# A change to a kernel

A Trainium2 kernel in raw Bass. Each change is traced through the code before it is run; then its result is given, and at the end why.

## The inputs

From the reference program:

~~~python
D_MODEL = 1024
BATCH = 1
SEQ = 256
DEPTH = 1
DEC_BATCH = 8
DEC_SEQ = 8
PAST_LEN = 2048
PAGE_SIZE = 128
MIX_WIDTH = D_MODEL
RET_WIDTH = MIX_WIDTH // 2
RET_HEADS = 4
RET_HEAD_DIM = RET_WIDTH // RET_HEADS
MLSTM_WIDTH = MIX_WIDTH - RET_WIDTH
MLSTM_HEADS = 4
MLSTM_HEAD_DIM = MLSTM_WIDTH // MLSTM_HEADS
CONV_WIDTH = 4
CHUNK = 128
ROPE_BASE = 10000.0
N_EXPERTS = 32
TOP_K = 4
D_FF = D_MODEL
SWIGLU_LIMIT = 7.0
SWIGLU_ALPHA = 1.702
EXPERT_BLOCK = 128
N_MOD = 6
EPS = 1e-6
PROJ_SIZES = (RET_WIDTH, RET_WIDTH, RET_WIDTH, RET_WIDTH, 2 * MLSTM_WIDTH, MLSTM_WIDTH, MLSTM_WIDTH, MLSTM_HEADS, MLSTM_HEADS)
PROJ_COLS = sum(PROJ_SIZES)
kernel_name = 'hybrid_retention_mlstm_moe_step'
_drawn_inputs = setup_inputs
def setup_inputs(seed: int = 0) -> dict:
    key = jax.random.key(seed)
    ks = iter(jax.random.split(key, 32))
    f32 = jnp.float32
    def nrm(shape, scale):
        return jax.random.normal(next(ks), shape, f32) * scale
    return {
        'x_prompt': nrm((BATCH, SEQ, D_MODEL), 1.0),
        'x_sample': nrm((DEC_BATCH, DEC_SEQ, D_MODEL), 1.0),
        'c_prompt': nrm((BATCH, D_MODEL), 1.0),
        'c_sample': nrm((DEC_BATCH, D_MODEL), 1.0),
        'state_ret': nrm((DEPTH, DEC_BATCH, RET_HEADS, RET_HEAD_DIM, RET_HEAD_DIM), 0.5),
        'state_mlstm_c': nrm((DEPTH, DEC_BATCH, MLSTM_HEADS, MLSTM_HEAD_DIM, MLSTM_HEAD_DIM), 0.5),
        'state_mlstm_n': nrm((DEPTH, DEC_BATCH, MLSTM_HEADS, MLSTM_HEAD_DIM), 0.5),
        'state_mlstm_m': nrm((DEPTH, DEC_BATCH, MLSTM_HEADS), 1.0),
        'state_conv': nrm((DEPTH, DEC_BATCH, CONV_WIDTH - 1, 2 * MLSTM_WIDTH), 1.0),
        'w_mod': nrm((DEPTH, D_MODEL, N_MOD * D_MODEL), 0.5 * D_MODEL ** -0.5),
        'b_mod': nrm((DEPTH, N_MOD * D_MODEL), 0.02),
        'g_mix': 1.0 + nrm((DEPTH, D_MODEL), 0.02),
        'g_ffn': 1.0 + nrm((DEPTH, D_MODEL), 0.02),
        'w_in': nrm((DEPTH, D_MODEL, PROJ_COLS), D_MODEL ** -0.5),
        'b_igate': nrm((DEPTH, MLSTM_HEADS), 0.1),
        'b_fgate': jnp.linspace(3.0, 6.0, MLSTM_HEADS, dtype=f32)[None, :] + nrm((DEPTH, MLSTM_HEADS), 0.1),
        'w_conv': nrm((DEPTH, CONV_WIDTH, 2 * MLSTM_WIDTH), CONV_WIDTH ** -0.5),
        'b_conv': nrm((DEPTH, 2 * MLSTM_WIDTH), 0.02),
        'g_ret': 1.0 + nrm((DEPTH, RET_HEADS, RET_HEAD_DIM), 0.02),
        'g_mlstm': 1.0 + nrm((DEPTH, MLSTM_HEADS, MLSTM_HEAD_DIM), 0.02),
        'w_out': nrm((DEPTH, MIX_WIDTH, D_MODEL), MIX_WIDTH ** -0.5),
        'w_router': nrm((DEPTH, D_MODEL, N_EXPERTS), D_MODEL ** -0.5),
        'b_router': nrm((DEPTH, N_EXPERTS), 0.01),
        'w_up': nrm((DEPTH, N_EXPERTS, D_MODEL, 2 * D_FF), D_MODEL ** -0.5),
        'b_up': nrm((DEPTH, N_EXPERTS, 2 * D_FF), 0.02),
        'w_down': nrm((DEPTH, N_EXPERTS, D_FF, D_MODEL), D_FF ** -0.5),
        'b_down': nrm((DEPTH, N_EXPERTS, D_MODEL), 0.02),
        'g_final': 1.0 + nrm((D_MODEL,), 0.02),
    }
def setup_inputs(seed=0):
    import zlib
    import numpy as np
    out = dict(_drawn_inputs(seed))
    spreads = {}
    factors = {'g_ffn': 3.414,
     'g_ret': 7.69,
     'g_mlstm': 8.0,
     'b_router': 5.831,
     'b_up': 8.0,
     'b_down': 33.583,
     'g_final': 9.349}
    for name, (base, spread) in spreads.items():
        noise = np.random.default_rng([zlib.crc32(name.encode()), seed]).standard_normal(out[name].shape)
        drawn = base * np.exp(spread * noise) if base else spread * noise
        out[name] = __import__('jax').numpy.asarray(drawn.astype(out[name].dtype))
    for name, factor in factors.items():
        out[name] = (out[name] * factor).astype(out[name].dtype)
    return out
~~~

## The kernel

This version passes the check below. Parts that the changes do not touch are left out, as marked.

~~~python
import numpy as np
import concourse.bass as bass
from concourse import mybir
from contextlib import ExitStack
D = 1024
KD = D // 128
SEQ, NSEQ, TS = 256, 8, 8
NTOK = SEQ + NSEQ * TS
NT = 3
ROWS = [128, 128, 64]
H = 4
HD = 128
NE = 32
# ... lines 14 to 17 left out
BIG_BLOCK = 128
SIZES = (32, 64, 96, 128)
ROUNDS = -(-NTOK // BIG_BLOCK)
SLOT = 4096
def log_gamma():
    return np.log1p(-np.exp2(-5.0 - np.arange(H, dtype=np.float32))).astype(np.float32)
def constant_tables():
# ... lines 25 to 53 left out
    t["slots"] = np.tile(np.arange(1, ROUNDS * 128 + 1, dtype=f), (128, 1))
# ... lines 55 to 57 left out
def gate_selectors():
    s = np.zeros((128, 4, NTOK), np.float32)
    cond = np.concatenate([np.zeros(SEQ, int), 1 + np.arange(NSEQ * TS) // TS])
    for t in range(4):
        s[32 * t + cond, t, np.arange(NTOK)] = 1
    return s.reshape(128, 4 * NTOK)
def build(nc, a):
    F32, BF, I32, U32 = mybir.dt.float32, mybir.dt.bfloat16, mybir.dt.int32, mybir.dt.uint32
    ALU, ACT, AX = mybir.AluOpType, mybir.ActivationFunctionType, mybir.AxisListType
    X = AX.X
# ... lines 68 to 70 left out
    with ctx:
        WORDS = 53200
        mem = ctx.enter_context(nc.sbuf_tensor("mem", [128, WORDS], F32))
        psum = ctx.enter_context(nc.psum_tensor("psum", [128, 8, 512], F32))
        def at(off, *shape):
            n = int(np.prod(shape))
            assert off + n <= WORDS, (off, shape)
            v = mem[:, off:off + n]
            if len(shape) == 1:
                return v
            names = "abcd"[:len(shape)]
            return v.rearrange(f"p ({' '.join(names)}) -> p {' '.join(names)}",
                               **{k: s for k, s in zip(names, shape)})
        def at_bf(off, *shape):
            n = int(np.prod(shape))
            v = mem[:, off:off + n // 2].bitcast(BF)
# ... lines 87 to 93 left out
        def load_chunk(eng, n):
            return eng.dma_start(at(n % 4 * SLOT, SLOT), chunk_source(CH[n])).then_inc(loaded[n % 4], 16)
        cursor = [6 * SLOT]
        def take(n):
            o = cursor[0]
            cursor[0] += n
            assert cursor[0] <= WORDS, cursor[0]
            return o
        const_off = {}
        C0 = cursor[0]
        for k, v in tabs.items():
            const_off[k] = take(v.shape[1])
        CW = cursor[0] - C0
# ... lines 107 to 111 left out
        cT_off = take(KD * 32)
        cT = at(cT_off, KD, 32)
        P = at_bf(cT_off, NT, 128); bsel = at_bf(cT_off + 192, 128)
        parT = at(take(KD * 32), KD, 32)
        coefA_off = take(KD * 9)
        coefA = at(coefA_off, KD, 9)
        tri_bf = at_bf(coefA_off, 128)
        coefF = at(take(KD * 9), KD, 9)
        stat = at(take(160), 160)
        gt = {k: at(take(NT * H), NT, H) for k in
              ("ipre", "fpre", "fabs", "b", "g", "M", "mt", "mprev", "wint", "expm", "wk", "btot", "mlast")}
        igf = at(take(16), 16)
        m0all = at(take(32), NSEQ, H)
        m0tok = at(take(4), 4)
        cdec = at(take(64), 2, 32)
        nT = at(take(64), 2, 32)
        wg_off = take(KD * 8)
        wg = at(wg_off, KD, 8)
        ones_bf = at_bf(wg_off, 128)
        wr = at(take(KD * NE), KD, NE)
        selS = at(take(4 * 64), 4, 64)
        pos = at(take(NT * 33), NT, 33)
# ... lines 134 to 142 stand in the diff
        idx8 = mem[:, cursor[0]:cursor[0] + 24].bitcast(U32).rearrange("p (t k) -> p t k", t=NT)
        take(24)
        idxf = at(take(24), NT, 8)
        nmax = at(take(4), 4)
        logit = at(take(96), NT, 32)
        pexp = at(take(96), NT, 32)
        ss = at(take(12), 12)
        halves = at(take(4), 4)
        rs = at(take(8), 8)
        B0 = cursor[0]
        o = B0
        hT = at(o, KD, NTOK)
# ... lines 155 to 157 left out
        Pg = at(o + 1024, NT, 128); G = at(o + 1408, NTOK)
        o += KD * NTOK
        modr = at(o, 12, 128)
        yd = at(o, 2, 512)
        gateA_p = at(o, D); gateA_s = at(o + D, 512)
        o += 1536
        modT = at(o, 48, 9); o += 432
        rk = at(o, NT, 512); rv = at(o + 1536, NT, 512); yfin = at(o, NT, D); prow = at(o + 1536, D)
        acc = yfin; o += 3072
        mo = at(o, NT, 512); rg = at(o + 1536, NT, 512); xin = at(o, NT, D)
        h2p = at_bf(o, 3, NT, D); o += 3072
        rq = at(o, NT, 512); crow = at(o, D); o += 1536
        gateF_p = at(o, D); gateF_s = at(o + D, D)
        gnorm = at(o + 2 * D, 512)
# ... lines 172 to 174 left out
        qkT = at(o, KD, NTOK); o += KD * NTOK
        rT = at(o, KD, NTOK); xnT = rT; o += KD * NTOK
        x2 = at(o5, NT, D)
        lgT = at(o5 + 6144, NTOK)
        bias = at(o5 + 3072, 768)
# ... lines 180 to 186 stand in the diff
        tmpA = at(o, H, 128); o += 512
        assert o <= WORDS, o
        o = 4 * SLOT
        S0_near = at(o, 2, NSEQ, HD + 1); brow = at(o, 512); selP = at(o + 1536, 4, 128)
        o += 2 * NSEQ * (HD + 1)
        QM = at(o, 2, NSEQ, 72); QMF = at(o, 2, 576); o += 1152
        vmask0 = at(o, NSEQ, HD); convrow = at(o, D); lgTm = at(o, NTOK); o += 1024
# ... lines 194 to 198 left out
        nrow = at(o, 128); o += 128
        mlS = at(o, H, NSEQ); o += 32
        assert o <= 6 * SLOT, o
        def vmask(i):
            return vmask0 if i % 2 == 0 else at(2 * SLOT + 6 * NSEQ * (HD + 1), NSEQ, HD)
# ... lines 204 to 209 stand in the diff
        def tmpA_v(n):
            return tmpA.rearrange("p h j -> p (h j)")[0:n, 0:H * n]
        sems = {}
        def S(name):
# ... lines 214 to 221 stand in the diff
        piece_done = [S(f"piece{c}_done") for c in range(PIECES)]
        def piece_slot(c, *shape):
            return at(c * SLOT // 2, *shape)
        def by_size(eng, count, f):
            if count is None:
                f(SIZES[3])
                return
            with eng.If(count <= SIZES[1]):
                with eng.If(count <= SIZES[0]):
                    f(SIZES[0])
                with eng.Else():
                    f(SIZES[1])
                eng.nop()
            with eng.Else():
                with eng.If(count <= SIZES[2]):
                    f(SIZES[2])
                with eng.Else():
                    f(SIZES[3])
                eng.nop()
        def flat(bank0, n):
            return psum[:, bank0:bank0 + -(-n // 512), :].rearrange("p b n -> p (b n)")[:, 0:n]
        def rows_of(t):
            return flat(2 if t < 2 else 6, D)
        def chained(eng, name):
            n = [0]
            def step(ins):
                n[0] += 1
                ins.then_inc(S(name), 1)
                eng.wait_ge(S(name), n[0])
            return step
        COL = {"rq": 0, "rk": 512, "rv": 1024, "rg": 1536, "mqk0": 2048, "mqk1": 2560, "mv": 3072, "mo": 3584}
# ... lines 253 to 259 stand in the diff
            if name.startswith("out"):
                return a["out_chunks"][int(name[3:])]
            return a["in_chunks"][COL[name] // 512]
        BANKS = 6
# ... lines 264 to 282 left out
        Q = {n: q for q, n in enumerate(OUTS)}
        NQ = len(OUTS)
        GROUPS = [(0, 0), (1, 0), (0, 1), (1, 1), (0, 2), (1, 2)]
        def tok(t):
            return slice(128 * t, 128 * t + ROWS[t])
        block = ctx.enter_context(nc.Block())
        @block.sync
        def _(sp):
            sp.dma_start(crow[0:1, :], a["c_prompt"]).then_inc(S("c_in"), 16)
            sp.dma_start(crow[1:9, :], a["c_sample"]).then_inc(S("c_in"), 16)
            sp.dma_start(ident, a["tables"][:, 0:128]).then_inc(S("tables_in"), 16)
            for n in range(NCH):
                if n == 6:
                    sp.dma_start(at(C0 + 128, CW - 128), a["tables"][:, 128:CW]).then_inc(S("more_tables_in"), 16)
                    selectors = a["selectors"].rearrange("p (u t) -> p u t", u=4)
                    sp.dma_start(selP, selectors[:, :, 0:128]).then_inc(S("sel_in"), 16)
                    sp.dma_start(selS, selectors[:, :, SEQ:NTOK]).then_inc(S("sel_in"), 16)
                    sp.dma_start(wg.rearrange("p k n -> p (k n)"), a["gate_cols"]).then_inc(S("small_in"), 16)
                    sp.dma_start(wr.rearrange("p k n -> p (k n)"), a["router_rows"]).then_inc(S("small_in"), 16)
                    sp.dma_start(igf[:, 0:4], a["b_igate"][0].partition_broadcast(128)).then_inc(S("small_in"), 16)
                    sp.dma_start(igf[:, 4:8], a["b_fgate"][0].partition_broadcast(128)).then_inc(S("small_in"), 16)
                    sp.dma_start(brout, a["b_router"][0].partition_broadcast(128)).then_inc(S("small_in"), 16)
                    sp.dma_start(m0all[:, :, :], a["state_mlstm_m"][0].partition_broadcast(128)).then_inc(S("small_in"), 16)
                    sp.dma_start(m0tok[0:NSEQ * TS, :], a["state_mlstm_m"][0].unsqueeze(1).to_broadcast([NSEQ, TS, H]))\
                        .then_inc(S("small_in"), 16)
                if n >= 4:
                    sp.wait_ge(used[n % 4], n // 4)
                load_chunk(sp, n)
            def load_state(i):
                src = a["state_mlstm_c"] if i >= H else a["state_ret"]
                sp.dma_start(S0(i)[:, :, 0:HD], src[0][:, i % H].rearrange("b d e -> d b e"))\
                    .then_inc(S(f"S0_in{i}"), 16)
            for c in (2, 3):
                sp.wait_ge(used[c], USES[c])
            for i in range(2, 2 * H):
                load_state(i)
            sp.wait_ge(S("projected"), Q["gateA_s"] + 1)
            load_state(0)
            load_state(1)
            def expert_piece(e, c):
                if c < UP:
                    src = a["w_up"][0][e, 128 * c:128 * c + 128, :]
                    dst = piece_slot(c, 2 * D)
                else:
                    src = a["w_down"][0][e, 256 * (c - UP):256 * (c - UP) + 256, :].rearrange("(p h) n -> p h n", h=2)
                    dst = piece_slot(c, 2, D)
                sp.dma_start(dst, src).then_inc(piece_in[c], 16)
            for i in range(2 * H):
                sp.wait_ge(S("carriedS"), i + 1)
                dst = a["c_s"] if i >= H else a["ret_s"]
                sp.dma_start(dst[0][:, i % H].rearrange("b d e -> d b e"), S0(i)[:, :, 0:HD]).then_inc(S("S0_out"), 16)
            sp.wait_ge(S("S0_out"), 16 * 2 * H)
            for c in (2, 3, 4, 5, 0, 1):
                if c < 4:
                    sp.wait_ge(used[c], USES[c])
                elif c == 5:
                    sp.wait_ge(S("y_ready"), len(GROUPS))
                    sp.wait_ge(S("state_out"), 16 * STORES)
                expert_piece(0, 2 * c)
                expert_piece(0, 2 * c + 1)
            with sp.Fori(1, NE) as e:
                for c in range(PIECES):
# ... lines 345 to 351 stand in the diff
                        for c in range(PIECES):
                            sp.wait_ge(piece_done[c], r * NE + e)
# ... lines 354 to 360 stand in the diff
            def bank_free(q):
                if q >= BANKS:
                    pe.wait_ge(S("evacuated"), q - BANKS + 1)
            def take_chunk(n):
                pe.wait_ge(loaded[n % 4], 16 * (n // 4 + 1))
# ... lines 366 to 371 left out
            def mod_rows(name, n):
# ... lines 373 to 379 left out
                last.then_inc(used[n % 4], 1)
# ... lines 381 to 405 left out
            def gate_rows():
# ... lines 407 to 416 left out
                for n in range(2):
                    name = f"gateF_s{n}"
# ... lines 419 to 436 left out
            def turn_input(k):
                q = Q[f"xnT{k}"]
                bank_free(q)
                for t in range(NT):
                    last = pe.transpose(psum[:, q % BANKS, tok(t)], xin[0:ROWS[t], t, 128 * k:128 * k + 128],
# ... lines 442 to 467 left out
            for n in range(4, 20):
# ... lines 469 to 475 left out
                if name.startswith("mqk"):
                    for m in range(4):
# ... lines 478 to 484 left out
                        if m == 3:
                            last.then_inc(used[n % 4], 1)
                            pe.wait_ge(used[n % 4], n // 4 + 1)
                            pe.nop().then_inc(S("projected"), 1)
                        else:
                            last.then_inc(S("projected"), 1)
                else:
                    for t in range(NT):
# ... lines 493 to 503 left out
                        if t == 2:
                            last.then_inc(used[n % 4], 1)
                            pe.wait_ge(used[n % 4], n // 4 + 1)
                            pe.nop().then_inc(S("projected"), 1)
# ... lines 508 to 659 left out
            def turn_normed(t):
# ... lines 661 to 664 left out
                for k in range(KD):
                    last = pe.transpose(flat(0, D)[:, 128 * k:128 * k + n], yfin[0:n, t, 128 * k:128 * k + 128],
                                        ident[0:n, 0:n])
                last.then_inc(S("xn2_turned"), 1)
            def route_tile(t):
# ... lines 670 to 672 left out
                for k in range(KD):
                    last = pe.matmul(psum[0:32, 4, tok(t)], wr[:, k, :], hT[:, k, tok(t)],
                                     start=(k == 0), stop=(k == KD - 1))
                last.then_inc(S("routerT"), 1)
            def turn_logits(t):
# ... lines 678 to 681 left out
                pe.transpose(psum[0:n, 5, 32 * t:32 * t + 32], lgT[0:32, tok(t)], ident[0:32, 0:32])\
                    .then_inc(S("logits"), 1)
            def turn_rows(t):
# ... lines 685 to 690 left out
                for k in range(KD):
                    last = pe.transpose(rows_of(t)[0:ROWS[t], 128 * k:128 * k + 128], hT[:, k, tok(t)], ident)
# ... lines 693 to 722 left out
            pe.nop().then_inc(used[0], 1)
            out_product(2, 1)
            pe.wait_ge(S("outproj"), 6)
            pe.nop().then_inc(used[1], 1)
# ... lines 727 to 749 left out
            def gather(i, count):
# ... lines 751 to 759 left out
                if count is None:
                    products(128)
                    return
                with pe.If(count <= 64):
# ... lines 764 to 766 left out
            def up_products(slots, weights):
                if slots in (32, 96):
                    w = weights.rearrange("p (l n) -> p l n", l=2)
                    return [(psum[32 * q:32 * q + 32, g, :], slice(32 * g, 32 * g + 32), w[:, :, 256 * q:256 * q + 256])
                            for g in range(slots // 32) for q in range(4)]
                if slots == 64:
                    return [(psum[64 * q:64 * q + 64, lin, :], slice(0, 64),
# ... lines 774 to 780 stand in the diff
                        last = pe.matmul(out, xg[:, c, cols], moving, start=(c == 0), stop=False)
                    last.then_inc(piece_done[c], 1)
                pe.wait_ge(S("bsel_ready"), it + 1)
                for out, cols, moving in up_products(slots, bparts[:, 0:2 * D]):
                    last = pe.matmul(out, bsel[:, cols], moving, start=False, stop=True)
                last.then_inc(S("up_done"), 1)
            def turn_activations(it, slots):
                pe.wait_ge(S("act_ready"), it + 1)
                for j in range(KD * slots // 128):
                    last = pe.transpose(flat(0, D)[:, 128 * j:128 * j + 128],
# ... lines 791 to 793 left out
            def down(it, slots):
                tiles = 1 if slots == 96 else 128 // slots
                pieces = KD // tiles
                for u in range(2):
                    pe.matmul(psum[0:slots, 6 + u, :], bsel[:, 0:slots],
                              bparts[:, 2 * D + 512 * u:2 * D + 512 * u + 512], start=True, stop=False)
                pe.wait_ge(S("actT_ready"), it + 1)
                last = [None] * DOWN
                for j in range(pieces):
                    for u in range(2):
                        for q in range(tiles):
# ... lines 805 to 811 left out
                            if last[c] is None:
                                pe.wait_ge(piece_in[UP + c], 16 * (it + 1))
                            last[c] = pe.matmul(psum[slots * q:slots * q + slots, 6 + u, :], turned,
                                                piece_slot(UP + c, 2, D)[:, piece % 2, 512 * u:512 * u + 512],
                                                start=(j == 0 and q > 0), stop=(j == pieces - 1))
                for c in range(DOWN):
                    last[c].then_inc(piece_done[UP + c], 1)
            def scatter(it, t):
                for u in range(2):
                    out = psum[:, 2 + 2 * t + u, :] if t < 2 else psum[64 * u:64 * u + 64, 3, :]
                    last = pe.matmul(out, G[:, tok(t)], yd[:, u, :], start=True, stop=True)
# ... lines 823 to 832 stand in the diff
                pe.wait_ge(S("lin_clipped"), it + 1)
                scatter(it, 0)
                pe.wait_ge(S("xg_ready"), ig + 2)
                scatter(it, 1)
                by_size(pe, count, lambda slots: turn_activations(it, slots))
                pe.wait_ge(S("Pg_ready"), it + 1)
                pe.wait_ge(S("added"), 3 * it + 2)
                for t in range(NT):
                    n = ROWS[t]
                    last = pe.transpose(psum[:, 2, tok(t)], Pg[0:n, t, :], ident[0:n, 0:n])
                last.then_inc(S("Pg_turned"), 1)
                scatter(it, 2)
# ... lines 845 to 863 stand in the diff
                    with pe.Fori(0, NE) as e:
                        expert(r, e, r * NE + e, None, None)
                last_scatter(NE * ROUNDS)
            with pe.Else():
                last_scatter(NE)
        @block.scalar
        def _(act):
# ... lines 871 to 873 left out
            for dst, src in ((prow[0:4, :], a["w_conv"][0]), (prow[4:5, :], a["b_conv"]),
                             (prow[5:6, :], a["g_mix"]), (prow[6:7, :], a["g_ffn"]),
                             (prow[7:31, :], a["state_conv"][0].rearrange("b j n -> (b j) n"))):
                act.dma_start(dst, src).then_inc(S("params_in"), 16)
# ... lines 878 to 882 left out
            def evac(name, pairs):
                act.wait_ge(S("projected"), Q[name] + 1)
                for dst, src in pairs[:-1]:
                    act.copy(dst, src)
# ... lines 887 to 897 left out
            junk = at(o5, D)
            for t in range(NT):
                if t:
                    act.wait_ge(S("squares"), t)
                act.activation(junk[0:ROWS[t], :], xin[0:ROWS[t], t, :], ACT.Square,
                               accum_out=ss[0:ROWS[t], t:t + 1]).then_inc(S("squares"), 1)
            def evac_input(k):
                evac(f"xnT{k}", [(xnT[:, k, :], psum[:, bq(f"xnT{k}"), 0:NTOK])])
# ... lines 906 to 933 left out
            for n in range(4, 20):
# ... lines 935 to 937 left out
                elif name.startswith("mqk"):
                    for m in range(4):
                        k = 4 * int(name[3:]) + m
                        p = psum[:, bq(f"{name}_{m}"), :]
                        evac(f"{name}_{m}", [(xpp[:, k, 3:], p[:, 0:SEQ]),
                                             (xps[:, k, :, 3:], p[:, SEQ:NTOK].rearrange("p (b t) -> p b t", b=NSEQ))])
                else:
                    for t in range(NT):
                        b = bq(f"{name}_{t}")
                        if name == "mv":
                            def dst(n_, c0, c1):
                                return vaug[0:n_, t, c0 // 128:c1 // 128, 0:128]
                        else:
                            def dst(n_, c0, c1):
                                return DST[name][0:n_, t, c0:c1]
                        if t < 2:
# ... lines 954 to 956 left out
                            evac(f"{name}_{t}", [(dst(128, 0, 512), src)])
                        else:
                            pairs = []
                            for u in range(2):
# ... lines 961 to 963 left out
                                pairs.append((dst(64, 256 * u, 256 * u + 256), src))
                            evac(f"{name}_{t}", pairs)
                if name == "mqk1":
                    evac("gates", [(lgTm[0:8, :], psum[0:8, bq("gates"), 0:NTOK])])
# ... lines 968 to 1021 left out
            act.dma_start(x2[:, 0:2, :], a["x_prompt"][0].rearrange("(t p) d -> p t d", p=128)).then_inc(S("x2_in"), 16)
            act.dma_start(x2[0:64, 2, :], a["x_sample"].rearrange("b t d -> (b t) d")).then_inc(S("x2_in"), 16)
# ... lines 1024 to 1029 left out
            for k in range(KD):
                act.wait_ge(S("proj2"), k + 1)
                act.copy(hT[:, k, :], psum[:, k % 6, 0:NTOK]).then_inc(S("evac2"), 1)
            def square_half(t, u):
                i = 2 * t + u
                act.wait_ge(S("residual"), i + 1)
                act.wait_ge(S("squares"), 3 + i)
                act.activation(li[0:ROWS[t], u, :], x2[0:ROWS[t], t, 512 * u:512 * u + 512], ACT.Square,
                               accum_out=ss[0:ROWS[t], 3 + i:4 + i]).then_inc(S("squares"), 1)
            def copy_logits(t):
                act.wait_ge(S("routerT"), t + 1)
                act.copy(lgT[0:32, tok(t)], psum[0:32, 4, tok(t)]).then_inc(S("lgT_ready"), 1)
# ... lines 1042 to 1070 left out
            def copy_gathered(i, count):
                def copy(slots):
                    act.wait_ge(S("gathered"), i + 1)
                    act.copy(xg[:, :, 0:slots], flat(4, D).rearrange("p (k s) -> p k s", k=KD)[:, :, 0:slots])\
                       .then_inc(S("xg_ready"), 1)
                if count is None:
                    copy(128)
                    return
                with act.If(count <= 64):
# ... lines 1080 to 1082 left out
            def expert(r, e, it, count, count_next):
                ig = r * (NE + 1) + e
                def sigmoid(slots):
                    n = 8 * slots
                    act.wait_ge(S("gate_ready"), it + 1)
                    act.activation(sg.rearrange("p u n -> p (u n)")[:, 0:n], gt_.rearrange("p u n -> p (u n)")[:, 0:n],
                                   ACT.Sigmoid, scale=1.702).then_inc(S("sig_ready"), 1)
                def turned(slots):
                    n = 8 * slots
                    act.wait_ge(S("act_turned"), it + 1)
                    if slots == 96:
                        by_piece = actT.rearrange("p j s -> p (j s)")[:, 0:n] \
                            .rearrange("p (q h g s) -> p h g q s", q=4, h=2, g=3)
                        by_turn = flat(0, n).rearrange("p (g h q s) -> p h g q s", g=3, h=2, q=4)
# ... lines 1097 to 1099 left out
                    act.copy(actT.rearrange("p j s -> p (j s)")[:, 0:n], flat(0, n)).then_inc(S("actT_ready"), 1)
                by_size(act, count, sigmoid)
                copy_gathered(ig + 1, count_next)
                by_size(act, count, turned)
                act.wait_ge(S("Pg_turned"), it + 1)
                act.wait_ge(S("scattered"), 3 * it + 3)
                act.copy(G, psum[:, 2, 0:NTOK]).then_inc(S("G_ready"), 1)
                for c in range(UP, PIECES):
                    act.wait_ge(piece_done[c], it + 1)
                act.copy(yd.rearrange("p u n -> p (u n)"), flat(6, D)).then_inc(S("y_copied"), 1)
            act.wait_ge(S("P_zero"), 1)
            act.wait_ge(S("yd_zero"), 1)
            act.nop().then_inc(S("G_ready"), 1)
            act.nop().then_inc(S("y_copied"), 1)
            copy_gathered(0, None)
            act.wait_ge(S("counts_ready"), 1)
            with act.Fori(0, NE) as e:
# ... lines 1117 to 1123 stand in the diff
                    with act.Fori(0, NE) as e:
                        expert(r, e, r * NE + e, None, None)
# ... lines 1126 to 1141 stand in the diff
        def _(pool):
            step = chained(pool, "pool_step")
            pool.memset(cT, 0.0)
            pool.memset(halves, -0.5)
            pool.memset(ss, 1.0)
# ... lines 1147 to 1154 left out
            def rstd(out, src, scale):
                step(pool.tensor_scalar(out, src, scale, EPS, ALU.mult, ALU.add))
                return pool.tensor_tensor(out, out, halves[0:out.shape[0], 0:out.shape[1]], ALU.pow)
            pool.wait_ge(S("squares"), 3)
            rstd(rs[:, 0:3], ss[:, 0:3], 1.0 / D).then_inc(S("rstd_ready"), 1)
# ... lines 1160 to 1187 left out
            def mask_queries(i):
                q = (qkT if i >= H else rT)[:, i % H, SEQ:NTOK].rearrange("p (b t) -> p b t", b=NSEQ)
# ... lines 1190 to 1238 left out
            def row_rstd(t):
                pool.wait_ge(S("squares"), 5 + 2 * t)
                n = ROWS[t]
                r = rs[0:n, t:t + 1]
                step(pool.tensor_scalar(r, ss[0:n, 3 + 2 * t:4 + 2 * t], ss[0:n, 4 + 2 * t:5 + 2 * t], 1.0 / D,
                                        ALU.add, ALU.mult))
                step(pool.tensor_scalar(r, r, EPS, None, ALU.add))
# ... lines 1246 to 1250 left out
            pool.memset(G, 0.0)
            pool.wait_ge(S("residual"), 6)
            pool.memset(yd, 0.0).then_inc(S("yd_zero"), 1)
            def expert(r, e, it):
                pool.wait_ge(piece_done[UP], it + 1)
                pick_bias(e + 1)
# ... lines 1257 to 1276 stand in the diff
        def _(dve):
            step = chained(dve, "dve_step")
            TT, TSC, STT = dve.tensor_tensor, dve.tensor_scalar, dve.scalar_tensor_tensor
            dve.wait_ge(S("rstd_ready"), 1)
            for t in range(NT):
                TSC(xin[0:ROWS[t], t, :], xin[0:ROWS[t], t, :], rs[0:ROWS[t], t:t + 1], None, ALU.mult)\
                    .then_inc(S("xn_ready"), 1)
            def modulate():
                step(STT(coefA, modT[:, 8:16, :], 1.0, parT[:, :, 5:6].to_broadcast([128, KD, 9]), ALU.add, ALU.mult))
                def seqs(v):
                    return v[:, :, SEQ:NTOK].rearrange("p k (b t) -> p k b t", b=NSEQ)
                def cols(v):
                    return v.unsqueeze(3).to_broadcast([128, KD, NSEQ, TS])
                step(TT(seqs(hT), seqs(xnT), cols(coefA[:, :, 1:9]), ALU.mult))
                shift = cols(modT[:, 0:8, 1:9])
                for k in range(KD):
                    TT(seqs(hT)[:, k], seqs(hT)[:, k], shift[:, k], ALU.add)
                    TSC(hT[:, k, 0:SEQ], xnT[:, k, 0:SEQ], coefA[:, k, 0:1], modT[:, k, 0:1], ALU.mult, ALU.add)\
# ... lines 1295 to 1299 left out
            for j in range(4):
                for k in range(KD):
                    wj = parT[:, k, j:j + 1]
                    outs = (qkT[:, k, 0:SEQ], qkT[:, k, SEQ:NTOK].rearrange("p (b t) -> p b t", b=NSEQ))
                    ins = (xpp[:, k, j:j + SEQ], xps[:, k, :, j:j + TS])
                    for y, x in zip(outs, ins):
                        if j == 0:
                            last = TSC(y, x, wj, parT[:, k, 4:5], ALU.mult, ALU.add)
                        else:
                            last = STT(y, x, wj, y, ALU.mult, ALU.add)
# ... lines 1310 to 1316 left out
            for m, (name, z) in enumerate((("rq", rq), ("rk", rk))):
                for t in range(NT):
# ... lines 1319 to 1328 left out
                    last = TT(v[:, :, 1, :], ta[0:n, :, 1, :], tb[0:n, :, 1, :], ALU.add)
# ... lines 1330 to 1335 left out
            TT(gt["ipre"], gtok[:, :, 0:4], igf[:, 0:4].unsqueeze(1).to_broadcast([128, NT, H]), ALU.add)
            step(TT(gt["fpre"], gtok[:, :, 4:8], igf[:, 4:8].unsqueeze(1).to_broadcast([128, NT, H]), ALU.add))
            STT(gt["fabs"], gt["fpre"], -1.0, gt["fpre"], ALU.mult, ALU.max).then_inc(S("fabs_ready"), 1)
            dve.wait_ge(S("fexp"), 1)
            TSC(gt["fabs"], gt["fabs"], 1.0, None, ALU.add).then_inc(S("fabs_ready"), 1)
# ... lines 1341 to 1351 left out
            for t in range(NT):
# ... lines 1353 to 1355 left out
                if t == 1:
                    TT(gt["mprev"][:, 1, :], gt["mlast"][:, 0, :], gt["btot"][:, 0, :], ALU.add)
# ... lines 1358 to 1363 left out
                step(TT(tbv, psum[0:n, 6, 0:H * n].rearrange("p (h j) -> p h j", h=H),
                        mask[0:n, 0:n].unsqueeze(1).to_broadcast([n, H, n]), ALU.add))
                step(dve.reduce_max(M_[0:n, t, :], tbv, X))
                step(TT(M_[0:n, t, :], M_[0:n, t, :], gt["mprev"][0:n, t, :], ALU.max))
                TT(gt["mt"][0:n, t, :], b_[0:n, t, :], M_[0:n, t, :], ALU.add)
# ... lines 1369 to 1451 left out
            def combine(g):
# ... lines 1453 to 1459 left out
                else:
# ... lines 1461 to 1464 left out
                    TT(cv, cv, pair_view(1, n, w), ALU.add).then_inc(S("combined"), 1)
# ... lines 1466 to 1517 left out
            def residual(t, u):
                n = ROWS[t]
                dve.wait_ge(S("outproj"), 2 * t + u + 1)
                cols = slice(512 * u, 512 * u + 512)
# ... lines 1522 to 1529 left out
                TT(xs, xs, gated, ALU.add).then_inc(S("residual"), 1)
            def normalise(t):
                n = ROWS[t]
                dve.wait_ge(S("rstd_ready"), 2 + t)
                TSC(yfin[0:n, t, :], x2[0:n, t, :], rs[0:n, t:t + 1], None, ALU.mult).then_inc(S("xn2_ready"), 1)
            def modulate_tile(t):
# ... lines 1536 to 1545 left out
                def cols(v):
                    return v.unsqueeze(3).to_broadcast([128, KD, NSEQ, TS])
                dst = seqs(hT[:, :, SEQ:NTOK])
                step(TT(dst, seqs(src[:, :, 0:64]), cols(coefF[:, :, 1:9]), ALU.mult))
                TT(dst, dst, cols(modT[:, 24:32, 1:9]), ALU.add).then_inc(S("h2_ready"), 1)
# ... lines 1551 to 1558 left out
            def choose(t):
                n = ROWS[t]
                dve.wait_ge(S("logits"), t + 1)
                TT(logit[0:n, t, :], psum[0:n, 5, 32 * t:32 * t + 32], brout[0:n, :], ALU.add)\
# ... lines 1563 to 1573 left out
                for k in range(4):
                    if k == 0:
                        last = TSC(route[0:n, t, :], K("eidx")[0:n, :], idxf[0:n, t, 0:1], None, ALU.is_equal)
                    else:
                        last = STT(route[0:n, t, :], K("eidx")[0:n, :], idxf[0:n, t, k:k + 1], route[0:n, t, :],
                                   ALU.is_equal, ALU.add)
# ... lines 1580 to 1618 left out
            def expert(r, e, it, count):
                ig = r * (NE + 1) + e
                one_hot(r, e + 1, ig + 1)
                def weighted(slots):
                    first = r * 128 if isinstance(r, int) else None
                    sl = K("slots")[:, bass.ds(r * 128, 128)] if first is None else K("slots")[:, first:first + slots]
                    for t in range(NT):
                        n = ROWS[t]
                        last = TSC(Pg[0:n, t, :].rearrange("p (q s) -> p q s", s=slots),
                                   sl[0:n, :].unsqueeze(1).to_broadcast([n, 128 // slots, slots]),
                                   pos[0:n, t, bass.ds(e, 1)], gate[0:n, t, bass.ds(e, 1)], ALU.is_equal, ALU.mult)
                    last.then_inc(S("Pg_ready"), 1)
                def swiglu(slots):
                    n = 8 * slots
                    g_, s_, l_ = (v.rearrange("p u n -> p (u n)")[:, 0:n] for v in (gt_, sg, li))
                    gate_in = flat(0, n)
                    lin_in = psum[:, 0, 256:512] if slots == 32 else flat(slots // 64, n)
# ... lines 1636 to 1644 left out
                    STT(l_, l_, 1.0, g_, ALU.add, ALU.mult).then_inc(S("lin_gated"), 1)
                    dve.wait_ge(S("lin_gated"), it + 1)
                    dve.wait_ge(S("sig_ready"), it + 1)
                    TT(g_, l_, s_, ALU.mult).then_inc(S("act_ready"), 1)
                by_size(dve, count, lambda slots: weighted(128 if slots == 96 else slots))
                by_size(dve, count, swiglu)
                add_scattered(it)
            def add_scattered(it):
                for t in range(NT):
                    dve.wait_ge(S("scattered"), 3 * it + t + 1)
                    v = acc[:, t, :] if t < 2 else acc[:, 2, 0:512]
                    src = flat((2, 4, 3)[t], D if t < 2 else 512)
                    TT(v, v, src, ALU.add).then_inc(S("added"), 1)
# ... lines 1658 to 1688 stand in the diff
                step(TT(pexp[0:n, t, :], pexp[0:n, t, :], route[0:n, t, :], ALU.mult))
                step(dve.reduce_sum(nmax[0:n, t:t + 1], pexp[0:n, t, :], X))
                step(dve.reciprocal(nmax[0:n, t:t + 1], nmax[0:n, t:t + 1]))
# ... lines 1692 to 1703 stand in the diff
                    with dve.Fori(0, NE) as e:
                        expert(r, e, r * NE + e, None)
                finish(NE * ROUNDS)
# ... lines 1707 to 1715 stand in the diff
         ("ret_p", (1, 1, H, HD, HD)), ("c_p", (1, 1, H, HD, HD)), ("n_p", (1, 1, H, HD)), ("m_p", (1, 1, H)),
         ("conv_p", (1, 1, 3, D)),
         ("ret_s", (1, NSEQ, H, HD, HD)), ("c_s", (1, NSEQ, H, HD, HD)), ("n_s", (1, NSEQ, H, HD)),
         ("m_s", (1, NSEQ, H)), ("conv_s", (1, NSEQ, 3, D))]
def kernel(**inputs):
# ... lines 1721 to 1736 left out
    give("in_chunks", chunks(w_in[:, 0:4 * D]))
    give("out_chunks", chunks(np.asarray(inputs["w_out"])[0]))
    give("gate_cols", w_in[:, 4 * D:4 * D + 8].reshape(KD, 128, 8).transpose(1, 0, 2).reshape(128, KD * 8))
# ... lines 1740 to 1747 left out
~~~

## The check

Each version is built for the chip and then run in the instruction-level simulator with its race detector on. The run must end, and the outputs must be finite and agree with the reference within bounds. A version can fail by a data race, a semaphore race, a deadlock, NaN or inf, wrong values, a read of memory that it has not written, or a refusal by the build. The simulator fills memory that was never written with NaN and refuses most reads of bytes that still belong to an earlier tile.

## Change 1, to the kernel above

~~~diff
--- before.py
+++ after.py
@@ -134,9 +134,9 @@
         gate = at(take(NT * 33), NT, 33)
         route = at_bf(take(NT * NE // 2), NT, NE)
         brout = at(take(NE), NE)
-        counts = at(take(33), 33)
-        counts_i = mem[:, cursor[0]:cursor[0] + 33].bitcast(I32)
-        take(33)
+        counts = at(take(34), 34)
+        counts_i = mem[:, cursor[0]:cursor[0] + 34].bitcast(I32)
+        take(34)
         hr = at(take(4), 4)
         mv2 = at(take(8), H, 2)
         top8 = at(take(24), NT, 8)
@@ -180,7 +180,7 @@
         bias_parts = at_bf(o5 + 3840, 3, 768)
         gt_ = at(o5 + 3072, 2, 512); sg = at(o5 + 4096, 2, 512); li = at(o5 + 5120, 2, 512)
         actT = at(o5 + 6144, KD, 128); bparts = at_bf(o5 + 7168, 3 * D)
-        gfin = li
+        gfin = li; yd_gated = sg
         assert o5 + 7168 + 1536 <= WORDS, o5 + 8704
         vaug = at(o, NT, H, HD + 1); o += NT * H * (HD + 1)
         Wm = at(o, NT, H, 128); o += 1536
@@ -204,6 +204,7 @@
         def S0(i):
             return S0_near[:, i] if i < 2 else at(2 * SLOT + (i - 2) * NSEQ * (HD + 1), NSEQ, HD + 1)
         SMALL, STORES = 7, 6
+        LAST_ORDER = (2, 0, 1)
         SPLIT = [(0, 0), (1, 0), (0, 1), (2, 0), (1, 1), (0, 2), (2, 1), (1, 2), (2, 2)]
         def square_view(v, n):
             return v.rearrange("p h j -> p (h j)")[0:n, 0:H * n].rearrange("p (h j) -> p h j", h=H)
@@ -214,8 +215,8 @@
             if name not in sems:
                 sems[name] = ctx.enter_context(nc.semaphore(name))
             return sems[name]
-        loaded = [S(f"slot{c}_loaded") for c in range(6)]
-        used = [S(f"slot{c}_used") for c in range(6)]
+        loaded = [S(f"slot{c}_loaded") for c in range(4)]
+        used = [S(f"slot{c}_used") for c in range(4)]
         UP, DOWN = 8, 4
         PIECES = UP + DOWN
         piece_in = [S(f"piece{c}_in") for c in range(PIECES)]
@@ -253,7 +254,7 @@
         CH = (["mod0", "mod1", "mod2", "mod3", "mqk0", "mod4", "mqk1", "mod5", "rq", "mod6", "rk", "mod7",
                "mv", "mod8", "rv", "mod9", "mod10", "mod11", "mo", "rg", "out0", "out1"])
         NCH = len(CH)
-        USES = [len(range(c, NCH, 4)) if c < 4 else 0 for c in range(6)]
+        USES = [len(range(c, NCH, 4)) for c in range(4)]
         def chunk_source(name):
             if name.startswith("mod"):
                 return a["mod_chunks"][int(name[3:])]
@@ -345,7 +346,7 @@
                     sp.wait_ge(piece_done[c], e)
                     expert_piece(e, c)
             sp.wait_ge(S("counts_ready"), 1)
-            most = sp.value_load(counts_i[0:1, NE:NE + 1], min_val=0, max_val=NTOK)
+            most = sp.value_load(counts_i[0:1, NE + 1:NE + 2], min_val=0, max_val=NTOK)
             with sp.If(most > BIG_BLOCK):
                 with sp.Fori(1, ROUNDS) as r:
                     with sp.Fori(0, NE) as e:
@@ -354,7 +355,11 @@
                             expert_piece(e, c)
             with sp.Else():
                 sp.nop()
-            sp.wait_ge(S("y_out"), 16 * 2)
+            for i, t in enumerate(LAST_ORDER):
+                sp.wait_ge(S("y_final"), i + 1)
+                dst = a["y_prompt"][0][128 * t:128 * t + 128] if t < 2 else a["y_sample"].rearrange("b t d -> (b t) d")
+                sp.dma_start(dst, x2[0:ROWS[t], t, :]).then_inc(S("y_out"), 16)
+            sp.wait_ge(S("y_out"), 16 * 3)
             sp.wait_ge(S("state_out"), 16 * STORES)
         @block.tensor
         def _(pe):
@@ -774,7 +779,10 @@
                              weights[:, D * lin + 512 * q:D * lin + 512 * q + 512])
                             for lin in range(2) for q in range(2)]
                 return [(psum[:, b, :], slice(0, 128), weights[:, 512 * b:512 * b + 512]) for b in range(4)]
-            def up(it, slots):
+            def up(ig, it, slots):
+                pe.wait_ge(S("G_ready"), it + 1)
+                pe.wait_ge(S("added"), 3 * it + 1)
+                pe.wait_ge(S("xg_ready"), ig + 1)
                 for c in range(UP):
                     pe.wait_ge(piece_in[c], 16 * (it + 1))
                     for out, cols, moving in up_products(slots, piece_slot(c, 2 * D)):
@@ -823,10 +831,7 @@
                 last.then_inc(S("scattered"), 1)
             def expert(r, e, it, count, count_next):
                 ig = r * (NE + 1) + e
-                pe.wait_ge(S("xg_ready"), ig + 1)
-                pe.wait_ge(S("G_ready"), it + 1)
-                pe.wait_ge(S("added"), 3 * it + 1)
-                by_size(pe, count, lambda slots: up(it, slots))
+                by_size(pe, count, lambda slots: up(ig, it, slots))
                 gather(ig + 1, count_next)
                 pe.wait_ge(S("y_copied"), it + 1)
                 pe.wait_ge(S("gate_ready"), it + 1)
@@ -845,19 +850,23 @@
                 by_size(pe, count, lambda slots: down(it, slots))
             def last_scatter(its):
                 pe.wait_ge(S("G_ready"), its + 1)
+                pe.wait_ge(S("added"), 3 * its + 1)
                 pe.wait_ge(S("y_copied"), its + 1)
-                pe.wait_ge(S("added"), 3 * its + 1)
-                for t in range(NT):
-                    if t == 2:
-                        pe.wait_ge(S("added"), 3 * its + 2)
-                    scatter(its, t)
+                for u in range(2):
+                    last = pe.matmul(psum[64 * u:64 * u + 64, 0, :], G[:, tok(2)], yd[:, u, :], start=True, stop=True)
+                last.then_inc(S("last_scattered"), 1)
+                pe.wait_ge(S("y_gated"), 1)
+                for t in range(2):
+                    for u in range(2):
+                        last = pe.matmul(psum[:, 2 + 2 * t + u, :], G[:, tok(t)], yd_gated[:, u, :], start=True, stop=True)
+                    last.then_inc(S("last_scattered"), 1)
             gather_first()
             pe.wait_ge(S("counts_ready"), 1)
             with pe.Fori(0, NE) as e:
                 count = pe.value_load(counts_i[0:1, bass.ds(e, 1)], min_val=0, max_val=NTOK)
                 count_next = pe.value_load(counts_i[0:1, bass.ds(e + 1, 1)], min_val=0, max_val=NTOK)
                 expert(0, e, e, count, count_next)
-            most = pe.value_load(counts_i[0:1, NE:NE + 1], min_val=0, max_val=NTOK)
+            most = pe.value_load(counts_i[0:1, NE + 1:NE + 2], min_val=0, max_val=NTOK)
             with pe.If(most > BIG_BLOCK):
                 with pe.Fori(1, ROUNDS) as r:
                     gather(r * (NE + 1), None)
@@ -1117,7 +1126,7 @@
                 count = act.value_load(counts_i[0:1, bass.ds(e, 1)], min_val=0, max_val=NTOK)
                 count_next = act.value_load(counts_i[0:1, bass.ds(e + 1, 1)], min_val=0, max_val=NTOK)
                 expert(0, e, e, count, count_next)
-            most = act.value_load(counts_i[0:1, NE:NE + 1], min_val=0, max_val=NTOK)
+            most = act.value_load(counts_i[0:1, NE + 1:NE + 2], min_val=0, max_val=NTOK)
             with act.If(most > BIG_BLOCK):
                 with act.Fori(1, ROUNDS) as r:
                     copy_gathered(r * (NE + 1), None)
@@ -1126,16 +1135,12 @@
             with act.Else():
                 act.nop()
             act.dma_start(gfin.rearrange("p u n -> p (u n)"), a["g_final"].partition_broadcast(128)).then_inc(S("gfin_in"), 16)
-            for t in range(NT):
-                act.wait_ge(S("x3_ready"), t + 1)
-                act.wait_ge(S("squares"), 9 + t)
+            for i, t in enumerate(LAST_ORDER):
+                act.wait_ge(S("x3_ready"), i + 1)
+                act.wait_ge(S("squares"), 9 + i)
                 act.activation(gt_.rearrange("p u n -> p (u n)")[0:ROWS[t], :], x2[0:ROWS[t], t, :], ACT.Square,
                                accum_out=ss[0:ROWS[t], t:t + 1]).then_inc(S("squares"), 1)
-            act.wait_ge(S("y_final"), 2)
-            act.dma_start(a["y_prompt"][0].rearrange("(t p) d -> p t d", p=128), x2[:, 0:2, :]).then_inc(S("y_out"), 16)
-            act.wait_ge(S("y_final"), 3)
-            act.dma_start(a["y_sample"].rearrange("b t d -> (b t) d"), x2[0:64, 2, :]).then_inc(S("y_out"), 16)
-            act.wait_ge(S("y_out"), 32)
+            act.wait_ge(S("y_out"), 48)
             act.wait_ge(S("state_out"), 16 * STORES)
             act.wait_ge(S("conv_out"), 32)
         @block.gpsimd
@@ -1257,20 +1262,31 @@
             def pick_bias(e):
                 col = bass.ds(e, 1) if not isinstance(e, int) else slice(e, e + 1)
                 pool.tensor_copy(bsel, K("biasrow")[:, col].to_broadcast([128, 128])).then_inc(S("bsel_ready"), 1)
+            def add_samples(its, picks):
+                end_step = chained(pool, "pool_end_step")
+                pool.wait_ge(S("bsel_ready"), picks)
+                pool.wait_ge(S("added"), 3 * its + 1)
+                end_step(pool.tensor_copy(acc[0:64, 2, 512:D], acc[64:128, 2, 0:512]))
+                end_step(pool.tensor_tensor(acc[0:64, 2, :], acc[0:64, 2, :], gateF_s[0:64, :], ALU.mult))
+                pool.tensor_tensor(x2[0:64, 2, :], x2[0:64, 2, :], acc[0:64, 2, :], ALU.add).then_inc(S("samples_added"), 1)
             pool.wait_ge(S("bparts_in"), 16 * 12)
             pick_bias(0)
-            with pool.Fori(0, NE) as e:
+            with pool.Fori(0, NE - 1) as e:
                 expert(0, e, e)
             pool.wait_ge(S("counts_ready"), 1)
-            most = pool.value_load(counts_i[0:1, NE:NE + 1], min_val=0, max_val=NTOK)
+            most = pool.value_load(counts_i[0:1, NE + 1:NE + 2], min_val=0, max_val=NTOK)
             with pool.If(most > BIG_BLOCK):
+                pool.wait_ge(piece_done[UP], NE)
+                pick_bias(0)
                 with pool.Fori(1, ROUNDS) as r:
                     with pool.Fori(0, NE) as e:
                         expert(r, e, r * NE + e)
+                add_samples(NE * ROUNDS, NE * ROUNDS + 1)
             with pool.Else():
-                pool.nop()
-            for t in range(NT):
-                pool.wait_ge(S("squares"), 10 + t)
+                add_samples(NE, NE)
+            pool.wait_ge(S("samples_added"), 1)
+            for i, t in enumerate(LAST_ORDER):
+                pool.wait_ge(S("squares"), 10 + i)
                 n = ROWS[t]
                 rstd(rs[0:n, t:t + 1], ss[0:n, t:t + 1], 1.0 / D).then_inc(S("rstd3"), 1)
         @block.vector
@@ -1658,31 +1674,32 @@
                 dve.wait_ge(S("added"), 3 * it + 4)
             def finish(its):
                 finish_step = chained(dve, "finish_step")
-                finish_step(dve.tensor_copy(acc[0:64, 2, 512:D], acc[64:128, 2, 0:512]))
-                for t in range(NT):
-                    n = ROWS[t]
-                    gate = gateF_p if t < 2 else gateF_s[0:64]
-                    finish_step(TT(acc[0:n, t, :], acc[0:n, t, :], gate, ALU.mult))
-                    finish_step(TT(x2[0:n, t, :], x2[0:n, t, :], acc[0:n, t, :], ALU.add))
-                for t in range(NT):
-                    n = ROWS[t]
-                    dve.wait_ge(S("scattered"), 3 * its + t + 1)
-                    if t < 2:
-                        TT(acc[:, t, :], flat(2 + 2 * t, D), gateF_p, ALU.mult).then_inc(S("added"), 1)
-                        dve.wait_ge(S("added"), 3 * its + 2 + t)
-                    else:
-                        for u in range(2):
-                            cols = slice(512 * u, 512 * u + 512)
-                            last = TT(acc[0:64, 2, cols], psum[64 * u:64 * u + 64, 3, :], gateF_s[0:64, cols], ALU.mult)
-                        finish_step(last)
-                    TT(x2[0:n, t, :], x2[0:n, t, :], acc[0:n, t, :], ALU.add).then_inc(S("x3_ready"), 1)
+                for t in range(2):
+                    finish_step(TT(acc[:, t, :], acc[:, t, :], gateF_p, ALU.mult))
+                    finish_step(TT(x2[:, t, :], x2[:, t, :], acc[:, t, :], ALU.add))
+                for c in range(UP, PIECES):
+                    dve.wait_ge(piece_done[c], its)
+                dve.wait_ge(S("act_ready"), its)
+                TT(yd_gated.rearrange("p u n -> p (u n)"), flat(6, D), gateF_p, ALU.mult).then_inc(S("y_gated"), 1)
+                dve.wait_ge(S("samples_added"), 1)
+                dve.wait_ge(S("last_scattered"), 1)
+                for u in range(2):
+                    cols = slice(512 * u, 512 * u + 512)
+                    last = TT(acc[0:64, 2, cols], psum[64 * u:64 * u + 64, 0, :], gateF_s[0:64, cols], ALU.mult)
+                finish_step(last)
+                TT(x2[0:64, 2, :], x2[0:64, 2, :], acc[0:64, 2, :], ALU.add).then_inc(S("x3_ready"), 1)
+                for t in range(2):
+                    dve.wait_ge(S("last_scattered"), 2 + t)
+                    TT(x2[:, t, :], x2[:, t, :], flat(2 + 2 * t, D), ALU.add).then_inc(S("x3_ready"), 1)
             one_hot(0, 0, 0)
             leave_rest(2, 0)
             leave_rest(1, 1)
             leave_rest(2, 1)
+            dve.memset(counts[:, NE:NE + 1], 0.0)
             step(dve.tensor_copy(counts[:, 0:NE], psum[:, 0, 0:32]))
-            step(dve.reduce_max(counts[:, NE:NE + 1], counts[:, 0:NE], X))
+            step(dve.reduce_max(counts[:, NE + 1:NE + 2], counts[:, 0:NE], X))
             dve.tensor_copy(counts_i, counts).then_inc(S("counts_ready"), 1)
+            dve.nop().then_inc(S("added"), 1)
             dve.wait_ge(S("softmax_exp"), 1)
             for t in range(NT):
                 n = ROWS[t]
@@ -1692,12 +1709,11 @@
                 step(TSC(gate[0:n, t, 0:NE], pexp[0:n, t, :], nmax[0:n, t:t + 1], None, ALU.mult))
             for part in range(3):
                 dve.wait_ge(S(f"part{part}"), NT)
-            dve.memset(acc, 0.0).then_inc(S("added"), 1)
-            dve.wait_ge(S("added"), 1)
+            step(dve.memset(acc, 0.0))
             with dve.Fori(0, NE) as e:
                 count = dve.value_load(counts_i[0:1, bass.ds(e, 1)], min_val=0, max_val=NTOK)
                 expert(0, e, e, count)
-            most = dve.value_load(counts_i[0:1, NE:NE + 1], min_val=0, max_val=NTOK)
+            most = dve.value_load(counts_i[0:1, NE + 1:NE + 2], min_val=0, max_val=NTOK)
             with dve.If(most > BIG_BLOCK):
                 with dve.Fori(1, ROUNDS) as r:
                     one_hot(r, 0, r * (NE + 1))
@@ -1707,9 +1723,9 @@
             with dve.Else():
                 finish(NE)
             dve.wait_ge(S("gfin_in"), 16)
-            for t in range(NT):
-                n = ROWS[t]
-                dve.wait_ge(S("rstd3"), t + 1)
+            for i, t in enumerate(LAST_ORDER):
+                n = ROWS[t]
+                dve.wait_ge(S("rstd3"), i + 1)
                 STT(x2[0:n, t, :], x2[0:n, t, :], rs[0:n, t:t + 1], gfin.rearrange("p u n -> p (u n)")[0:n, :],
                     ALU.mult, ALU.mult).then_inc(S("y_final"), 1)
 _OUTS = [("y_prompt", (1, SEQ, D)), ("y_sample", (NSEQ, TS, D)),
~~~

### Trace

1. The hunks, in order.
- `counts`, `counts_i` grow from 33 to 34 words.
- New alias `yd_gated = sg`; `LAST_ORDER = (2, 0, 1)`.
- `loaded`, `used`, `USES` shrink to 4 entries.
- SP: `most` read from column 33; SP issues three output DMAs (`y_final`, `y_out` to 48).
- PE: the waits on `G_ready`, `added`, `xg_ready` move into `up`.
- PE `last_scatter`: samples into bank 0, prompt tiles from `yd_gated` into banks 2 to 5; new `last_scattered`, `y_gated`.
- ACT: column 33; squares in `LAST_ORDER`; output DMAs removed; waits `y_out` 48.
- Pool: loop of 31 trips, `add_samples` on `acc[.,2,.]` and `x2[0:64,2]`, `samples_added`.
- DVE `finish`: new read of `flat(6, D)` into `yd_gated`; new order.
- DVE: memset of `counts[:, 32]`; first `added` increment moved to a `nop`; `acc` memset under `step`.
- DVE tail in `LAST_ORDER`.

2. Counts. Column 32 is written by the memset, 0 to 31 by the stepped copy, 33 by the stepped `reduce_max`; the copy into `counts_i` reads all 34 after two intervening, waited DVE instructions. At e = 31 `count_next` reads column 32, value 0, and takes the `count <= 64` branch on PE and ACT alike. All five engines read `most` from column 33. The growth is 2 words; the total cannot be formed from the printed lines.

3. Shorter lists. The SP loop indexes `used[c]` and `USES[c]` only under `c < 4`, and the other printed uses are `n % 4`, 0 to 3. Nothing printed indexes 4 or 5.

4. The `nop` on `added`. The Trainium skill, "PSUM — Partial Sum Buffer", states that an increment on a nop is no completion signal. What does `added >= 1` guard? `up` at it = 0 writes banks 0 to 3. The DVE read `psum[:, 0, 0:32]` sits in `step(...)`, so the sequencer has waited for it before it reaches the nop; the `leave_rest` calls come before that in the queue. PE also waits `counts_ready` before its loop. `acc` is next touched by DVE's `add_scattered`, behind `step(dve.memset(acc, 0.0))`. ACT's readers of `rows_of` stand in left-out lines. Values: 1 after the nop, 4 after it = 0, 49 after it = 15, 97 after it = 31, matching `3 * it + 4`.

5. Waits moved into `up`. `by_size` runs exactly one branch, so each trip waits once for the same values as before: (1, 1, 1) at it = 0 and (32, 94, 32) at it = 31.

6. Pool picks. One pick before the loop and 31 in it give `bsel_ready` = 32; PE's last wait in round 0 is `it + 1` = 32. The Else branch waits `bsel_ready` 32 and `added` 97, both reached. In the If branch the extra `pick_bias(0)` waits `piece_done[UP]` 32 and makes 33; 64 more make 97 = `NE * ROUNDS + 1`. The numbers agree in both branches.

7. `add_samples`. All operands are SBUF, legal for GpSimd. The copy moves partitions 64 to 127 to 0 to 63; the Trainium skill does not say whether a GpSimd `tensor_copy` with differing start partitions builds. `end_step` separates the three instructions. `added >= 97` follows the last DVE add into `acc[:, 2, 0:512]`. Meanwhile DVE works on `acc[:, 0:2]` and `x2[:, 0:2]`, which are other bytes, and touches tile 2 only after `dve.wait_ge(S("samples_added"), 1)`.

8. `yd_gated` as a buffer. Its earlier user is `TT(g_, l_, s_, ...)`, which increments `act_ready`; `dve.wait_ge(S("act_ready"), its)` waits 32. PE reads it after `y_gated` 1, and all 1024 columns on 128 partitions are written. Gating before the scatter equals gating after it if `gateF_p` holds one row on every partition; its writer is left out.

9. The new read of banks 6 and 7. In the last trip, it = 31, ACT runs
`for c in range(UP, PIECES): act.wait_ge(piece_done[c], it + 1)` and then `act.copy(yd..., flat(6, D)).then_inc(S("y_copied"), 1)`.
DVE in `finish(32)` runs `dve.wait_ge(piece_done[c], its)` for the same four semaphores at the same value 32, waits `act_ready` 32, long since met, and issues `TT(yd_gated..., flat(6, D), gateF_p, ALU.mult)`.
Does anything order the two? DVE's waits before that line are `added` 97, `finish_step`, `piece_done[8..11]` and `act_ready`. None follows `y_copied` 33. ACT's waits before its copy are `Pg_turned` 32, `scattered` 96 and `piece_done`; none follows `y_gated`. PE waits for both `y_copied` and `y_gated`, but that orders only PE's matmuls. DVE's four `finish_step` instructions can end while PE is still in `down`, so both engines may be released by the same last `piece_done` increment and begin at column 0 of bank 6 on all four quadrants.
The Trainium skill, "PSUM — Partial Sum Buffer", states that two engines on one bank and quadrant at once raise a collision error, a ScalarE read against a VectorE read included, and that colliding readers mostly get wrong data. Before the change only ACT read these banks at the end. The pair is unordered on every schedule and in both branches (its = 32 or 96): a PSUM bank conflict.

10. `last_scatter`. Bank 0 was last read by ACT's `turned` copy, and `down` waited `actT_ready` 32. Bank 2 is free after `G_ready` 33, banks 2 to 5 after `added` 97, banks 4 and 5 also after `xg_ready` 33, waited as `ig + 2` in the last trip. Each matmul has `start=True, stop=True`; the two halves in bank 0 lie in different quadrants. DVE reads bank 0 at `last_scattered` 1, banks 2 and 3 at 2, banks 4 and 5 at 3, each after PE's last write to those banks.

11. Tail. `x3_ready` rises for tiles 2, 0, 1, the order of `LAST_ORDER`. `squares` stands at 3 + 6 = 9; ACT waits 9, 10, 11 and Pool waits 10, 11, 12, so `rstd3` and `y_final` run 1 to 3 in the same tile order. SP's DMA for tile t follows `y_final` i + 1. `y_out` is waited only at its full 48, by SP and ACT. The removed `scattered` and `added` increments beyond 96 and 97 have no waiter left. No cycle appears: `y_gated` needs `piece_done` and `act_ready`, `samples_added` needs `added` and `bsel_ready`.

12. Weighing. Semaphore counts, aliases and values close. One fault is left: the ACT copy and the DVE multiply both read banks 6 and 7 with no semaphore between them (step 9). It does not depend on the data. Both accesses are reads, so a detector that tracks only writes would let the version through; the check counts bank conflicts among its races. The cross-partition Pool copy of step 7 is a lesser doubt at build time. The forecast is a data race on PSUM banks 6 and 7.

Verdict before the run: it fails with a data race (chance of passing: 33 in 100).

### Result

The version failed with a data race.

~~~text
PsumBankConflict: PSUM bank conflict (core 0): DVE READ(psum) and the earlier Activation READ(psum) both use PSUM bank 6, partitions 0-31, and nothing orders them: the earlier instruction is Activation instruction #335 and engine DVE is only synchronized with Activation instructions through #333.
Prior Instruction I-3290 : ACT TensorCopy wait:S[piece11_done]>=R[Activation_tmp_3277] out=[dt.float32@mem_set+31979:[[53200, 128], [1, 1024]]] in=[dt.float32@psum_set+3072:[[4096, 128], [1, 1024]]]  update:S[y_copied]++1
Current Instruction I-4732 : DVE TensorTensor wait:S[act_ready]>=32 out=[dt.float32@mem_set+48499:[[53200, 128], [1, 1024]]] in=[dt.float32@psum_set+3072:[[4096, 128], [1, 1024]], dt.float32@mem_set+41627:[[53200, 128], [1, 1024]]] op=AluOpType.mult  update:S[y_gated]++1
~~~

## Trying a fix

Step 9 found this fault: ACT I-3290 and DVE I-4732 both read bank 6 on partitions 0-31, unordered. DVE must wait for `y_copied` at `its + 1`, because the opening `act.nop()` supplies one count and each trip adds one.

~~~diff
--- before.py
+++ after.py
@@ -1681,4 +1681,5 @@
                     dve.wait_ge(piece_done[c], its)
                 dve.wait_ge(S("act_ready"), its)
+                dve.wait_ge(S("y_copied"), its + 1)
                 TT(yd_gated.rearrange("p u n -> p (u n)"), flat(6, D), gateF_p, ALU.mult).then_inc(S("y_gated"), 1)
                 dve.wait_ge(S("samples_added"), 1)
~~~

`y_copied` is raised by the ACT copy itself and reaches 33 or 97 only when the last copy has completed, so the DVE read of banks 6 and 7 follows it. No deadlock is added: that copy needs `Pg_turned`, `scattered` and `piece_done`, none of which depends on `finish`. The remaining risk is a second fault in the new tail, such as the Pool adds or the reordered outputs, that the first conflict hid; the counts traced there close. Chance of passing: 88 in 100.

The patched version passed the check.

The run confirms that one wait for `y_copied` orders the two reads and that no second fault shows; the patched version was not run on a chip. The message's wait for `act_ready` at 32 places the run in the `finish(NE)` branch, so the count of 97 was not exercised there. The patch cures the fault and gives up only the overlap of the two reads. The four `piece_done` waits beside it in `finish` are now redundant.

## Why change 1 failed

The rule comes from the message and from the Trainium skill, "PSUM — Partial Sum Buffer": two engines may not use one bank and quadrant at once, read against read included. On a chip such a collision would be expected to raise an error and give wrong data whenever the reads overlap (not run). Before the change no printed DVE line read those banks in the expert loop or after it.

The trace in hindsight. Step 9 decided it: it listed the waits of both readers of `flat(6, D)` and named the pair that the message reports. One detail of step 3 is false: the other printed uses are not all `n % 4`, since SP also loops `for c in (2, 3)` over `used[c]` and `USES[c]`, and PE increments `used[0]` and `used[1]`; its conclusion that nothing printed indexes 4 or 5 stands. The results settle two doubts: the checker does report a read against a read in one bank (step 12), and the Pool copy from partitions 64 to 127 into 0 to 63 (step 7) builds and stands unchanged in the patched version, which shows nothing about the chip. Steps 4 (ACT's readers of `rows_of`), 8 (the writer of `gateF_p`) and 10 (the left-out `gather` body) rested partly on left-out lines.

To carry over. When a change gives a quadrant of a PSUM bank a new reader on a second engine, check that a semaphore orders it against the existing reader of that quadrant. Waiting on the same producer semaphore orders each reader after the matmuls but not after the other reader.
